# A change to a kernel

A Trainium2 kernel in raw Bass. Each change is traced through the code before it is run; then its result is given, and at the end why.

## The inputs

From the reference program:

~~~python
D_MODEL = 1024
BATCH = 1
SEQ = 512
DEPTH = 2
N_EVEN = (DEPTH + 1) // 2
N_ODD = DEPTH // 2
EPS = 1e-6
NEG_INF = -1e30
Q_BLOCK = 128
FOX_WIDTH = D_MODEL // 2
FOX_HEAD_DIM = 64
FOX_HEADS = FOX_WIDTH // FOX_HEAD_DIM
SC_WIDTH = D_MODEL - FOX_WIDTH
SC_GROUPS = SC_WIDTH // 64
SC_K = 3
AB_IN = 3 * FOX_WIDTH + FOX_HEADS + 3 * SC_WIDTH
LRU_WIDTH = D_MODEL
LRU_BW = 256
LRU_BLOCKS = LRU_WIDTH // LRU_BW
RG_CONV_K = 4
RG_C = 8.0
RG_MIN_RAD = 0.9
RG_MAX_RAD = 0.999
MEM_LEN = 256
MEM_HEADS = 4
MEM_HEAD_DIM = D_MODEL // MEM_HEADS
D_FF = ((8 * D_MODEL // 3 + 255) // 256) * 256
D_MIX = D_MODEL
POOL_WIDTH = D_MIX // 4
POOL_WINDOWS = (2, 4, 8, 16)
POOL_GROUP_DIM = POOL_WIDTH // len(POOL_WINDOWS)
NSA_WIDTH = D_MIX - POOL_WIDTH
N_Q_HEADS = 8
HEAD_DIM = NSA_WIDTH // N_Q_HEADS
N_KV_GROUPS = 2
HEADS_PER_GROUP = N_Q_HEADS // N_KV_GROUPS
KV_WIDTH = N_KV_GROUPS * HEAD_DIM
N_BRANCHES = 3
CMP_STRIDE = 16
CMP_BLOCK = 2 * CMP_STRIDE
SLC_BLOCK = 64
WINDOW = 512
def setup_inputs(seed=0):
    out = dict(first_inputs(seed))
    for name, value in second_inputs(seed + 1).items():
        if name != "x":
            out[name + "_2"] = value
    return out
def setup_inputs(seed=0):
    import zlib
    import numpy as np
    out = dict(_drawn_inputs(seed))
    spreads = {}
    factors = {'g_mix_post': 2.668,
     'g_cross_pre': 3.039,
     'g_cross_post': 2.722,
     'g_ffn_pre': 2.776,
     'g_ffn_post': 3.911,
     'c_conv_b': 3.164,
     'c_b_a': 39.359,
     'c_b_i': 8.0,
     'pool_scale_2': 22.623,
     'cmp_pos_k_2': 90.331,
     'cmp_k_w1_2': 2.841,
     'cmp_k_w2_2': 2.874,
     'cmp_pos_v_2': 33.072,
     'ln1_b_2': 3.445,
     'b_gate_2': 2.855}
    for name, (base, spread) in spreads.items():
        noise = np.random.default_rng([zlib.crc32(name.encode()), seed]).standard_normal(out[name].shape)
        drawn = base * np.exp(spread * noise) if base else spread * noise
        out[name] = jnp.asarray(drawn.astype(out[name].dtype))
    for name, factor in factors.items():
        out[name] = (out[name] * factor).astype(out[name].dtype)
    return out
~~~

## The kernel

This version passes the check below. Parts that the changes do not touch are left out, as marked.

~~~python
from contextlib import ExitStack
import numpy as np
import concourse.bass as bass
from concourse import mybir
F32 = mybir.dt.float32
F32R = mybir.dt.float32r
BF16 = mybir.dt.bfloat16
ALU = mybir.AluOpType
ACT = mybir.ActivationFunctionType
AX = mybir.AxisListType
S = 512
D = 1024
NT = 4
NK = 8
# ... lines 15 to 21 left out
NC_BLK = 31
# ... lines 23 to 26 left out
def shape_constants():
# ... lines 28 to 31 left out
    end = np.arange(NC_BLK)[None, None, :] * 16 + 31
# ... lines 33 to 39 left out
def packed_columns():
    head = lambda base, h: list(range(base + 96 * h, base + 96 * (h + 1)))
    order = list(range(256))
# ... lines 43 to 51 left out
class Count:
    def __init__(self, sem, by=1):
        self.sem, self.by, self.n, self.points, self.known = sem, by, 0, {}, False
# ... lines 55 to 63 left out
    def at(self, *point):
        return self.sem, self.points[point] if self.known else self.by
    def now(self):
        return self.sem, self.n
    def restart(self):
        self.n, self.known = 0, True
class Gate:
    def __init__(self, e):
        self.e, self.met = e, {}
    def wait_ge(self, sem, value):
        if self.met.get(sem.name, 0) < value:
            self.met[sem.name] = value
            self.e.wait_ge(sem, value)
# ... lines 77 to 151 left out
def build(nc, T, out):
    with ExitStack() as ctx:
# ... lines 154 to 157 left out
        X = sb("X", [128, NT, D])
        HT = sb("HT", [128, 2, NK, S], F32R)
# ... lines 160 to 163 left out
        BIG = sb("BIG", [128, 11264])
# ... lines 165 to 169 left out
        STAT = sb("STAT", [128, 96])
# ... lines 171 to 179 left out
        P = ctx.enter_context(nc.psum_tensor("P", [128, 8, 512], F32))
# ... lines 181 to 185 left out
        mm, ac, ve = counter("matmul_done"), counter("scalar_done"), counter("vector_done")
# ... lines 187 to 206 left out
        F_V = BIG[:, 8192:10240].rearrange("p (t n) -> p t n", t=NT)
        F_ON = BIG[:, 10240:11264].rearrange("p (a n) -> p a n", a=2)
# ... lines 209 to 227 left out
        L_CB, L_BA, L_BI = VC[:, 60:68], VC[:, 68:76], VC[:, 76:84]
        N_Q = BIG[0:96, 0:4096].rearrange("p (h n) -> p h n", h=8)
        N_K = BIG[0:96, 4096:6144].rearrange("p (z g n) -> p z g n", z=2, g=2)
        N_V = BIG[:, 6144:7680].rearrange("p (z t n) -> p z t n", z=2, t=NT)
# ... lines 232 to 235 left out
        N_ON = BIG[:, 7680:9216].rearrange("p (a n) -> p a n", a=2)
        N_TMP = BIG[:, 9216:9984]
# ... lines 238 to 247 left out
        rms = {"start": (False, True, 2), "fox": (True, True, 4), "x0": (True, True, 2), "f0": (True, True, 2),
               "lru": (True, True, 4), "x1": (True, True, 2), "f1": (True, False, 2)}
# ... lines 250 to 261 stand in the diff
                         sum=STAT[:, 16 + 4 * t + h:17 + 4 * t + h],
                         o=P[:, O_BANK[t % 2] + h // 2, (h % 2) * 256:(h % 2) * 256 + 256],
# ... lines 264 to 275 stand in the diff
        on_parts = {"f": (0, 4, F_ON), "x": (0, 8, X_ON), "n": (2, 6, N_ON)}
        where = {}
        def att_steps(s):
            items = items_of[s]()
            n = len(items)
            later = []
            for i in range(n + 3):
                if 0 <= i - 3 < n and items[i - 3]["last"]:
                    later.append((i + 2, i - 3))
                done = [j for at, j in later if at <= i or i == n + 2]
# ... lines 286 to 304 stand in the diff
            for t in range(NT):
                sp.dma_start(X[:, t, :], T["x"][0, tcol(t), :]).then_inc(x_in[t].sem, x_in[t].up("x"))
            for n, (_, src, p, k, w) in enumerate(units):
# ... lines 308 to 312 left out
            for t in range(NT):
                g.wait_ge(*ve.at("f5", "x", t))
            sp.dma_start(out[0].rearrange("(t p) n -> p t n", p=128), X[:, :, :]).then_inc(stored.sem, stored.up("out"))
            g.wait_ge(*stored.at("out"))
        def gpsimd(po):
# ... lines 318 to 351 left out
            for l in range(2):
                for part in range(3):
                    s = (f"f{2 + 2 * l}", f"n{l}", f"f{3 + 2 * l}")[part]
                    before = ("f1", "f2", "n0", "f3", "f4", "n1")[3 * l + part]
                    g.wait_ge(*(mm.at(s, "t", 63) if part == 1 else ve.at(before, "x", 3)))
                    gain(0, s, T[("ln1_g_2", "ln2_g_2", "ln3_g_2")[part]][l])
                    gain(1, s, T[("ln1_b_2", "ln2_b_2", "ln3_b_2")[part]][l])
        def tensor(pe):
# ... lines 360 to 362 left out
            def room(b, *until):
                for count, point in held[b]:
                    g.wait_ge(*count.at(*point))
                held[b] = list(until)
                return b
# ... lines 368 to 376 left out
            def tr(o, i, n=128):
                return pe.transpose(o, i, IDENT[0:n, 0:n])
            def take(name):
                n = U[name]
                _, _, _, k, w = units[n]
# ... lines 382 to 390 left out
            def turn(s, t):
# ... lines 392 to 399 left out
            def first_feats(names, prev, points, until):
                g.wait_ge(*ve.at(prev, "lo", 1, 1))
                turns[ALL] = 4
                for lo, hi in ((0, 256), (256, 512)):
# ... lines 404 to 407 left out
                    for i in range(4):
                        w = take(names[i // 2])
                        c = 128 * (i % 2)
                        b = room(i, until[i]) if not lo else i
# ... lines 412 to 414 left out
                        last.then_inc(mm.sem, mm.up(*(points[i] if lo else ("half", *points[i]))))
                for name in names:
                    drop(name)
                for i in range(4):
                    where[points[i]] = i
            def out_proj(s, nk, operand, points, plain=False):
                names = down_units(s, nk)
                groups = [[k] for k in range(0, nk - 4, 2)] + [[nk - 4, nk - 2]]
                for group in groups:
                    last_group = len(group) == 2
                    for t in range(NT):
                        if group[0] == 0:
                            room(2 * t, (ve, (s, "yfree", t)))
                            room(2 * t + 1, (ve, (s, "yfree", t)))
                        for k0 in group:
                            w = take(names[k0 // 2])
                            for j in range(2):
                                k = k0 + j
                                g.wait_ge(*points(k))
                                lh, ll = operand(k)
                                for half in range(2):
                                    c = slice(half * 512, half * 512 + 512)
                                    last = mm3(P[:, 2 * t + half, :], lh[:, tcol(t)], ll[:, tcol(t)], w[0][:, j, c],
                                               w[1][:, j, c], k == 0, k == nk - 1)
                        if last_group:
                            last.then_inc(mm.sem, mm.up(s, "y", t))
                            if t >= 2 and not plain:
                                turn(s, t - 2)
                    if not last_group:
                        last.then_inc(mm.sem, mm.up(s, "group", group[0]))
# ... lines 445 to 456 stand in the diff
                    if a:
# ... lines 458 to 462 left out
                        kx = a["kext"]
                        for j, (l, r) in enumerate(a["qk"]):
                            last = pe.matmul(P[:, b, 0:kx], l, r, start=j == 0, stop=j == len(a["qk"]) - 1 and a["diag"] is None)
                        if a["diag"] is not None:
                            d0 = a["diag"]
                            last = pe.matmul(P[:, b, d0:d0 + 128], IDB, CAUSB, start=False, stop=True)
                        last.then_inc(mm.sem, mm.up(s, "s", i))
                    if b_:
                        j0 = i - 2
                        b = pick(tbank, (ve if j0 % 2 else ac, (s, "tc", j0)))
                        where[s, "t", j0] = b
                        g.wait_ge(*ac.at(s, "e", j0))
# ... lines 475 to 485 stand in the diff
                            last = pe.matmul(c_["o"], PTB[j0 % NP][:, j * 128:(j + 1) * 128], c_["v"][j], start=j == 0, stop=j == nj - 1)
                        last.then_inc(mm.sem, mm.up(s, "o", j0))
                    for it in ends:
                        if s[0] == "n" and not it["br"]:
                            continue
                        t, (k0, nk, on) = it["t"], on_parts[s[0]]
                        g.wait_ge(*ve.at(s, "on", "x", t))
                        for j0 in range(0, nk, 4):
# ... lines 494 to 501 stand in the diff
                    g.wait_ge(*ve.at("mem", l, t))
                    for half in range(2):
                        b = pick(ALL, (ve, ("mem", l, "lo", t, half)))
                        where["mem", l, t, half] = b
                        for j in range(4):
                            k = 4 * half + j
                            last = tr(P[:, b, j * 128:(j + 1) * 128], BC[:, t, k * 128:(k + 1) * 128])
                        last.then_inc(mm.sem, mm.up("mem", l, "T", t, half))
            def start():
                g.wait_ge(*consts_in.at("consts"))
                turn("start", 0)
                turn("start", 1)
                g.wait_ge(*small_in.at("all"))
                room(0, (ve, ("vectors",)))
                tr(P[:, 0, 0:96], BIG[0:96, 0:128], 96).then_inc(mm.sem, mm.up("vectors"))
                room(1, (ve, ("positions",)))
                for i in range(4):
                    last = tr(P[0:96, 1, i * 32:(i + 1) * 32], BIG[0:32, 128 + 96 * i:224 + 96 * i], 32)
                last.then_inc(mm.sem, mm.up("positions"))
            def fox():
# ... lines 522 to 553 left out
                vb = [pick(ALL, (ve, ("fox", "v", t))) for t in range(NT)]
                for t in range(NT):
                    where["fox", "v", t] = vb[t]
                for k0 in (0, 4):
                    w = take(("fox", "v", k0))
                    for k in range(4):
                        for t in range(NT):
                            last = mm3(P[:, vb[t], :], HT[:, 0, k0 + k, tcol(t)], HT[:, 1, k0 + k, tcol(t)], w[0][:, k, :],
                                       w[1][:, k, :], k0 + k == 0, k0 + k == 7)
                    last.then_inc(mm.sem, mm.up("fox", "v", k0))
                    drop(("fox", "v", k0))
                attend("fox", [ac.at("fox", "qk", 7), ve.at("fox", "qk", 7), cum_in.at("q"), ve.at("fox", "v", 3)])
                g.wait_ge(*ve.at("fox", "olo", 3, 0))
                out_proj("fox", 8, ht_operand, lambda k: ve.at("fox", "ybs", k - 4) if k >= 4 else ve.at("fox", "olo", 3, 0), plain=True)
            def cross(l):
                s, prev = f"x{l}", ("fox", "lru")[l]
                turns[ALL] = 0
                g.wait_ge(*ve.at("mem", l, "lo", 1, 1))
                mt = lambda k: (MT[:, 0, k, :], MT[:, 1, k, :])
# ... lines 573 to 579 left out
                for t in range(NT):
                    turn(prev, t)
                for t in range(4):
                    room(t, (ve, (s, "v", t)))
# ... lines 584 to 594 left out
                for c in range(4):
                    w = take((s, "q", c))
                    for j in range(2):
                        i = 2 * c + j
                        b = where[s, "q", i] = pick(ALL, (ac, (s, "q", i)))
                        feat(w, 128 * j, 128, b, (s, "q", i))
                    drop((s, "q", c))
                attend(s, [ac.at(s, "q", 7), ve.at(s, "v", 3)])
                out_proj(s, 8, ht_operand, lambda k: ve.at(s, "olo", 3, 4))
            def ffn(s, prev):
                slot = lambda k: (RB4[:, 0, k, :], RB4[:, 1, k, :]) if k < 4 else (H4(0, (k - 4) % NK), H4(1, (k - 4) % NK))
                for i in range(11):
                    if i == 0:
                        first_feats([(s, "g", 0), (s, "u", 0)], prev, [(s, "g", 0), (s, "g", 1), (s, "u", 0), (s, "u", 1)],
                                    [(ac, (s, "g", 0)), (ac, (s, "g", 1)), (ve, (s, "act", 0)), (ve, (s, "act", 1))])
                        continue
                    for name, count, point in (("g", ac, "g"), ("u", ve, "act")):
                        w = take((s, name, i))
                        for j in range(2):
                            f = 2 * i + j
                            b = where[s, name, f] = pick(ALL, (count, (s, point, f)))
                            feat(w, 128 * j, 128, b, (s, name, f))
                        drop((s, name, i))
                out_proj(s, 22, slot, lambda k: ve.at(s, "slot", k))
            def lru():
                first_feats([("lru", "u", 0), ("lru", "u", 1)], "f0", [("lru", "u", i) for i in range(4)],
                            [(ac, ("lru", "us", i)) for i in range(4)])
                for n in range(4):
                    if 0 < n < 3:
# ... lines 624 to 643 left out
                    for j in range(2):
                        i = 2 * n + j
                        b = where["lru", "g", i] = pick(ALL, (ac, ("lru", "g", i)))
                        feat(w, 128 * j, 128, b, ("lru", "g", i))
                    drop(("lru", "g", n))
                out_proj("lru", 8, ht_operand, lambda k: ve.at("lru", "ys", k), plain=True)
            def nsa(l, prev):
                s = f"n{l}"
                kc_until = lambda i: (ac, (s, "kc", i))
                first_feats([(s, "c", 0), (s, "q", 0)], prev, [(s, "c", 0), (s, "c", 1), (s, "q", 0), (s, "q", 1)],
                            [(ac, (s, "kc", 0)), (ac, (s, "kc", 1)), (ac, (s, "q", 0)), (ac, (s, "q", 1))])
# ... lines 655 to 659 left out
                def compress(z):
                    b = where[s, "cmp", z] = pick(ALL, (ac, (s, "gh", z)))
                    g.wait_ge(*ve.at(s, "blk", z))
                    for j0 in (0, 16):
                        w = take((s, "w1", z, j0))
                        for j in range(16):
                            jj = j0 + j
                            last = mm3(P[0:96, b, 0:62], w[0][:, j, :], w[1][:, j, :], N_BR[:, 0, jj], N_BR[:, 1, jj],
                                       jj == 0, jj == 31)
                        last.then_inc(mm.sem, mm.up(s, "cmp", z, j0))
                        drop((s, "w1", z, j0))
# ... lines 671 to 712 left out
                for i in range(2):
                    b = where[s, "pool", i] = pick(ALL, (ve, (s, "yp", i)))
                    g.wait_ge(*ve.at(s, "pooled", i))
                    pe.matmul(P[:, b, :], PW[:, l, i, :], N_R[:, i, :], start=True, stop=True).then_inc(mm.sem, mm.up(s, "pool", i))
                def scores(t):
                    b = where[s, "cs", t] = pick((2, 3), (ve, (s, "s8", t)))
                    g.wait_ge(*ve.at(s, "second", 1))
                    g.wait_ge(*ac.at(s, "q", 5))
                    for h in range(8):
                        gg = h // 4
                        last = pe.matmul(P[:, b, h * 31:(h + 1) * 31], N_Q[:, h, tcol(t)], N_KCMP[:, gg * 31:(gg + 1) * 31],
                                         start=True, stop=True)
                    last.then_inc(mm.sem, mm.up(s, "cs", t))
                def cmp_turn(t):
                    for q in range(2):
                        b = where[s, "ct", t, q] = pick((4, 5), (ac, (s, "cpt", t, q)))
                        g.wait_ge(*ve.at(s, "p8", t))
                        for hh in range(4):
# ... lines 731 to 754 stand in the diff
            cross(0)
            ffn("f0", "x0")
            lru()
# ... lines 758 to 776 left out
        for z, name in enumerate(("cmp_pos_k_2", "cmp_pos_v_2")):
# ... lines 778 to 791 left out
        def scalar(a):
            g = Gate(a)
            def hi(n):
                _, _, p, k, w = units[n]
# ... lines 796 to 802 left out
            def fn(o, i, f, *point, **kw):
# ... lines 804 to 811 left out
            def turn(s, t):
# ... lines 813 to 817 left out
            def norm_tile(s, t, between=None):
# ... lines 819 to 848 left out
                fn(z, z, ACT.Identity, s, "xh", t, scale=col(2), bias=col(3))
            def down(s, nk, prepare=None, plain=False):
# ... lines 851 to 856 left out
                for t in range(NT):
                    if t >= 2 and not plain:
                        turn(s, t - 2)
                    norm_tile(s, t, (lambda: after(names[-2])) if t == NT - 1 else None)
                if plain:
                    after(names[-1])
            def attend(s, hook=None):
                items = items_of[s]()
                for i, it, b_, c_, ends in att_steps(s):
                    if hook:
                        hook(i)
                    if it:
                        kx = it["kext"]
# ... lines 870 to 879 stand in the diff
                        g.wait_ge(*mm.at(s, "t", j))
                        if j >= NP:
                            g.wait_ge(*mm.at(s, "o", j - NP))
                        a.copy(PTB[j % NP][:, 0:kx], P[:, where[s, "t", j], 0:kx]).then_inc(ac.sem, ac.up(s, "tc", j))
                    for it in ends:
                        if s[0] == "n" and not it["br"]:
                            continue
                        t, (k0, nk, _) = it["t"], on_parts[s[0]]
                        for j0 in range(0, nk, 4):
                            m = min(4, nk - j0)
                            g.wait_ge(*mm.at(s, "O", t, j0))
                            ps = P[:, where[s, "O", t, j0], 0:m * 128].rearrange("p (j n) -> p j n", j=m)
                            a.copy(HT[:, 0, k0 + j0:k0 + j0 + m, tcol(t)], ps).then_inc(ac.sem, ac.up(s, "ohi", t, j0))
            def memory_stats(l, junk):
                for t in range(2):
                    g.wait_ge(*mem_in.at(l))
                    s1, s2 = STAT[:, 88 + t:89 + t], STAT[:, 90 + t:91 + t]
                    fn(junk, BC[:, t, :], ACT.Square, accum_out=s1)
                    g.wait_ge(*ac.now())
                    fn(s2, s1, ACT.Ln, scale=1.0 / D, bias=EPSC[:, 0:1])
# ... lines 900 to 930 left out
            def fox():
# ... lines 932 to 941 left out
                        a.copy(F_C[j], P[:, where["fox", "c", i], :]).then_inc(ac.sem, ac.up("fox", "c", i))
# ... lines 943 to 963 left out
                        a.mul(dst, ps, 0.125).then_inc(ac.sem, ac.up("fox", "qk", i))
                    else:
                        g.wait_ge(*ve.at("fox", "yb", 3))
                        a.copy(dst, ps).then_inc(ac.sem, ac.up("fox", "qk", i))
# ... lines 968 to 972 left out
                for i in range(4):
                    g.wait_ge(*mm.at("fox", "v", 4))
                    g.wait_ge(*ve.at("fox", "yb", i))
                    a.copy(H4(0, 4 + i), F_YB[:, i, :]).then_inc(ac.sem, ac.up("fox", "ybs", i))
                g.wait_ge(*ve.at("fox", "ybs", 3))
# ... lines 978 to 999 left out
            def ffn(s, prev):
                slot = lambda k: RB4[:, 0, k, :] if k < 4 else H4(0, (k - 4) % NK)
# ... lines 1002 to 1004 left out
                def prepare(k):
# ... lines 1006 to 1012 left out
                    a.copy(slot(k), ACTS[:, k, :]).then_inc(ac.sem, ac.up(s, "slot", k))
# ... lines 1014 to 1031 left out
            def lru():
# ... lines 1033 to 1035 left out
                def inputs(n):
                    q = n % 2
                    for j in range(2):
# ... lines 1039 to 1044 left out
                        a.copy(L_US[:, j, 3:515], P[:, where["lru", "u", i], :]).then_inc(ac.sem, ac.up("lru", "us", i))
# ... lines 1046 to 1048 left out
                        fn(L_UC[:, q, j, :], L_US[:, j, 3:515], ACT.Identity, "lru", "uc", i, scale=L_CW[:, 3, i:i + 1],
                           bias=L_CB[:, i:i + 1])
# ... lines 1051 to 1053 left out
                        a.copy(L_UR[:, q, 0, j, :], L_UC[:, q, j, :]).then_inc(ac.sem, ac.up("lru", "ur", i))
# ... lines 1055 to 1096 left out
                for i in range(NK):
                    g.wait_ge(*mm.at("lru", "g", 7))
                    g.wait_ge(*ve.at("lru", "y", i))
                    a.copy(H4(0, i), L_Y[:, i, :]).then_inc(ac.sem, ac.up("lru", "ys", i))
# ... lines 1101 to 1103 left out
            def nsa(l, prev):
# ... lines 1105 to 1109 left out
                def head(name, i, whole, part, point, by=None):
# ... lines 1111 to 1113 left out
                    if by:
                        a.mul(whole, ps[0:96, :], by).then_inc(ac.sem, ac.up())
                        a.mul(part[j:j + 32, :], ps[96:128, :], by).then_inc(ac.sem, ac.up(s, point, i))
                    else:
                        a.copy(whole, ps[0:96, :]).then_inc(ac.sem, ac.up())
                        a.copy(part[j:j + 32, :], ps[96:128, :]).then_inc(ac.sem, ac.up(s, point, i))
# ... lines 1120 to 1163 left out
                fn(GT[:, :, :], GT[:, :, :], ACT.Sigmoid, s, "gt")
                a.preload_act_table_set("natural_log_exp_and_others")
                for i in range(2):
                    g.wait_ge(*mm.at(s, "pool", i))
                    fn(H4(0, i), P[:, where[s, "pool", i], :], ACT.Copy, s, "yp", i, scale=VC[:, 92 + 2 * l + i:93 + 2 * l + i])
                def scores(t):
                    g.wait_ge(*ve.at(s, "s8m", t))
                    fn(N_S8, N_S8, ACT.Exp, s, "e8", t)
                def cmp_turn(t):
# ... lines 1173 to 1188 stand in the diff
            start()
            fox()
# ... lines 1191 to 1201 left out
        def vector(v):
            g = Gate(v)
            def lo(n):
                _, _, p, k, w = units[n]
# ... lines 1206 to 1212 left out
            def tt(o, x, y, op, *point):
                v.tensor_tensor(o, x, y, op).then_inc(ve.sem, ve.up(*point))
# ... lines 1215 to 1227 left out
            def turn(s, t):
# ... lines 1229 to 1245 left out
            def norm_tile(s, t, between=None):
# ... lines 1247 to 1269 left out
                v.scalar_tensor_tensor(
                    out=z.rearrange("p (a n) -> p a n", a=2), in0=X[:, t, :].rearrange("p (a n) -> p a n", a=2), scalar=ALPHA,
                    in1=ybank(t), op0=ALU.mult, op1=ALU.add, accum_out=col(0)).then_inc(ve.sem, ve.up(s, "yfree", t))
                g.wait_ge(*ve.now())
                ts(col(1), col(0), -1.0 / D, None, ALU.mult, None, s, "mu", t)
# ... lines 1275 to 1278 left out
                g.wait_ge(*ac.at(s, "rs", t))
                tt(col(3), col(1), col(2), ALU.mult, s, "nb", t)
            def down(s, nk, prepare=None, plain=False):
# ... lines 1282 to 1287 left out
                for t in range(NT):
                    if t >= 2 and not plain:
                        turn(s, t - 2)
                    norm_tile(s, t, (lambda: after(names[-2])) if t == NT - 1 else None)
                if s not in rms:
                    affine(s, NT - 1)
                elif rms[s][1]:
# ... lines 1295 to 1311 stand in the diff
                        kx = b_["kext"]
                        g.wait_ge(*mm.at(s, "t", j))
# ... lines 1314 to 1319 stand in the diff
                        if s[0] == "n" and not it["br"]:
                            continue
                        t, (k0, nk, _) = it["t"], on_parts[s[0]]
                        for j0 in range(0, nk, 4):
                            m = min(4, nk - j0)
                            ps = P[:, where[s, "O", t, j0], 0:m * 128].rearrange("p (j n) -> p j n", j=m)
                            ks = slice(k0 + j0, k0 + j0 + m)
                            g.wait_ge(*ac.at(s, "ohi", t, j0))
                            rest(HT[:, 1, ks, tcol(t)], ps, HT[:, 0, ks, tcol(t)], s, "olo", t, j0)
            def memory_stats(l):
                for t in range(2):
                    g.wait_ge(*ac.at("mem", l, t))
                    ts(BC[:, t, :], BC[:, t, :], STAT[:, 88 + t:89 + t], None, ALU.mult, None, "mem", l, t)
# ... lines 1333 to 1367 left out
            def fox():
# ... lines 1369 to 1401 left out
                v.tensor_tensor_scan(c8, o8, l8, 0.0, ALU.mult, ALU.add).then_inc(ve.sem, ve.up())
# ... lines 1403 to 1407 left out
                for i in range(8):
# ... lines 1409 to 1411 left out
                    if i < 4:
                        g.wait_ge(*ve.at("fox", "cum"))
                        g.wait_ge(*cum_in.at("k"))
                        ts(dst, ps, 0.125, None, ALU.mult, None, "fox", "qk", i)
# ... lines 1416 to 1423 left out
                for t in range(NT):
                    g.wait_ge(*mm.at("fox", "v", 4))
                    cp(F_V[:, t, :], P[:, where["fox", "v", t], :], "fox", "v", t)
                for i in range(4):
                    g.wait_ge(*ac.at("fox", "ybs", i))
                    rest(H4(1, 4 + i), F_YB[:, i, :], H4(0, 4 + i), "fox", "ybs", i)
                def finish(it, j):
                    t = it["t"]
                    rs = STAT[:, 48 + 8 * t:56 + 8 * t]
                    g.wait_ge(*ac.at("fox", "e", j))
# ... lines 1434 to 1442 stand in the diff
                down("fox", 8, plain=True)
            def cross(l):
# ... lines 1445 to 1447 left out
                for t in range(NT):
                    turn(prev, t)
# ... lines 1450 to 1457 left out
                def finish(it, j):
                    t = it["t"]
                    b0 = it["obanks"][0]
                    rs = STAT[:, 48 + 4 * t:52 + 4 * t]
                    g.wait_ge(*ac.at(s, "e", j))
                    v.reciprocal(rs, STAT[:, 16 + 4 * t:20 + 4 * t]).then_inc(ve.sem, ve.up())
                    g.wait_ge(*ve.now())
                    g.wait_ge(*mm.at(s, "o", j))
                    if t >= 2:
                        g.wait_ge(*mm.at(s, "O", t - 2, 4))
# ... lines 1468 to 1473 left out
            def ffn(s, prev, scale):
                slot = lambda z, k: RB4[:, z, k, :] if k < 4 else H4(z, (k - 4) % NK)
# ... lines 1476 to 1478 left out
                def prepare(k):
                    if k < 22:
                        g.wait_ge(*ac.at(s, "slot", k))
# ... lines 1482 to 1498 left out
            def lru():
# ... lines 1500 to 1516 left out
                def gates(n):
# ... lines 1518 to 1540 left out
                    for j in range(2):
                        g.wait_ge(*ve.now())
                        v.tensor_tensor_scan(L_RG[:, j, :], L_AG[:, j, :], L_IG[:, j, :], 0.0, ALU.mult,
                                             ALU.add).then_inc(ve.sem, ve.up("lru", "h", 2 * n + j))
# ... lines 1545 to 1562 left out
                for i in range(NK):
                    g.wait_ge(*ac.at("lru", "ys", i))
# ... lines 1565 to 1568 left out
            def nsa(l, prev):
# ... lines 1570 to 1643 left out
                for t in range(NT):
                    b = where[s, "v", t]
                    g.wait_ge(*mm.at(s, "v", t))
                    tt(GT[:, t, :], P[:, b, 384:408], BG[:, l, :], ALU.add, s, "gt", t)
# ... lines 1648 to 1650 left out
                for i in range(2):
                    g.wait_ge(*ac.at(s, "yp", i))
                    sc = VC[:, 92 + 2 * l + i:93 + 2 * l + i]
                    stt(H4(1, i), P[:, where[s, "pool", i], :], sc, H4(0, i).bitcast(F32), ALU.mult, ALU.subtract, s, "yp", i)
                gates = lambda t, br: GT[:, t, :].rearrange("p (h c) -> p h c", c=3)[:, :, br]
                ov = lambda b0: P[:, b0:b0 + 2, 0:384].rearrange("p b (h d) -> p b h d", h=4)
                wv = lambda w8: w8.rearrange("p (b h) -> p b h", b=2).unsqueeze(3).broadcast_to([128, 2, 4, 96])
                ov4 = lambda ap: ap.rearrange("p (b h d) -> p b h d", b=2, h=4)
                m8 = STAT[:, 0:8]
# ... lines 1660 to 1667 stand in the diff
                    tt(N_S8, P[:, where[s, "cs", t], 0:248].rearrange("p (h n) -> p h n", h=8),
                       CADD[:, t, :].unsqueeze(1).broadcast_to([128, 8, 31]), ALU.add, s, "s8", t)
                    g.wait_ge(*ve.now())
                    v.tensor_reduce(m8, N_S8, AX.X, ALU.max).then_inc(ve.sem, ve.up())
                    g.wait_ge(*ve.now())
                    tt(N_S8, N_S8, m8.unsqueeze(2).broadcast_to([128, 8, 31]), ALU.subtract, s, "s8m", t)
                def cmp_norm(t):
                    g.wait_ge(*ac.at(s, "e8", t))
                    tt(N_S8, N_S8, CMUL[:, t, :].unsqueeze(1).broadcast_to([128, 8, 31]), ALU.mult, s, "p8", t)
                    g.wait_ge(*ve.now())
                    v.tensor_reduce(m8, N_S8, AX.X, ALU.add).then_inc(ve.sem, ve.up())
                    g.wait_ge(*ve.now())
                    ts(m8, m8, 1e-30, None, ALU.max, None)
                    g.wait_ge(*ve.now())
                    v.reciprocal(m8, m8).then_inc(ve.sem, ve.up())
                    g.wait_ge(*ve.now())
# ... lines 1684 to 1698 stand in the diff
                    g.wait_ge(*ac.at(s, "gt"))
# ... lines 1700 to 1718 stand in the diff
            cross(0)
            ffn("f0", "x0", 1.0)
# ... lines 1721 to 1736 left out
        def _(eng):
            tensor(eng)
        @block.scalar
        def _(eng):
            scalar(eng)
        @block.vector
        def _(eng):
            vector(eng)
        @block.gpsimd
        def _(eng):
            gpsimd(eng)
        @block.sync
        def _(eng):
# ... lines 1750 to 1772 left out
~~~

## The check

Each version is built for the chip and then run in the instruction-level simulator with its race detector on. The run must end, and the outputs must be finite and agree with the reference within bounds. A version can fail by a data race, a semaphore race, a deadlock, NaN or inf, wrong values, a read of memory that it has not written, or a refusal by the build. The simulator fills memory that was never written with NaN and refuses most reads of bytes that still belong to an earlier tile.

## Change 1, to the kernel above

~~~diff
--- before.py
+++ after.py
@@ -250,12 +250,21 @@
         norm_buf = [XN[:, 0, :], XN[:, 1, :], BIG[:, 9216:10240], BIG[:, 10240:11264]]
         turn_src = lambda s, t: norm_buf[t % rms[s][2]] if s in rms and rms[s][1] else X[:, t, :]
         O_BANK = [0, 6]
-        N_OB = lambda br: O_BANK[1 - br]
+        lane = lambda t: 1 if t >= 2 else 0
+        turn_before = {3: None, 0: None, 2: 3, 1: 0}
+        cmp_before = {3: 0, 1: 3, 2: 1}
+        def two_lanes(parts):
+            short = [(t, part, h) for t in (0, 1) for part in parts for h in range(8)]
+            long = [(t, part, h) for t in (3, 2) for part in parts for h in range(8)]
+            order = short[:4]
+            for a, b in zip(long[:-4], short[4:]):
+                order += [a, b]
+            return order + long[-4:]
         def fox_items():
-            return [dict(t=t, h=h, kext=128 * (t + 1), diag=128 * t, first=h == 0, last=h == 7, obanks=(t % 2,),
+            return [dict(t=t, h=h, kext=128 * (t + 1), diag=128 * t, first=h == 0, last=h == 7, obanks=(lane(t),),
                          qk=[(F_QA[0:66, h, tcol(t)], F_KA[0:66, h, 0:128 * (t + 1)])],
-                         sum=STAT[:, 16 + 8 * t + h:17 + 8 * t + h], o=P[:, t % 2, h * 64:(h + 1) * 64],
-                         v=[F_V[:, j, h * 64:(h + 1) * 64] for j in range(t + 1)]) for t in range(NT) for h in range(8)]
+                         sum=STAT[:, 16 + 8 * t + h:17 + 8 * t + h], o=P[:, lane(t), h * 64:(h + 1) * 64],
+                         v=[F_V[:, j, h * 64:(h + 1) * 64] for j in range(t + 1)]) for t, _, h in two_lanes((0,))]
         def cross_items():
             return [dict(t=t, h=h, kext=256, diag=None, first=h == 0, last=h == 3, obanks=(O_BANK[t % 2], O_BANK[t % 2] + 1),
                          qk=[(X_Q[:, 2 * h + j, tcol(t)], X_K[:, 2 * h + j, :]) for j in range(2)],
@@ -264,12 +273,12 @@
                          v=[X_V[:, j, h * 256:(h + 1) * 256] for j in range(2)]) for t in range(NT) for h in range(4)]
         def nsa_items():
             return [dict(t=t, br=br, h=h, kext=128 * (t + 1), diag=128 * t, first=h == 0, last=h == 7,
-                         obanks=(N_OB(br), N_OB(br) + 1),
+                         obanks=(O_BANK[lane(t)], O_BANK[lane(t)] + 1),
                          qk=[(N_Q[:, h, tcol(t)], N_K[:, br, h // 4, 0:128 * (t + 1)])],
-                         sum=STAT[:, 16 + 16 * (t % 2) + 8 * br + h:17 + 16 * (t % 2) + 8 * br + h],
-                         o=P[:, N_OB(br) + h // 4, (h % 4) * 96:(h % 4) * 96 + 96],
+                         sum=STAT[:, 16 + 16 * lane(t) + 8 * br + h:17 + 16 * lane(t) + 8 * br + h],
+                         o=P[:, O_BANK[lane(t)] + h // 4, (h % 4) * 96:(h % 4) * 96 + 96],
                          v=[N_V[:, br, j, (h // 4) * 96:(h // 4) * 96 + 96] for j in range(t + 1)])
-                    for t in range(NT) for br in range(2) for h in range(8)]
+                    for t, br, h in two_lanes((0, 1))]
         items_of = {"fox": fox_items, "x0": cross_items, "x1": cross_items, "n0": nsa_items, "n1": nsa_items}
         s_banks = {"f": (2, 3, 4), "x": (2, 3), "n": (2, 3)}
         t_banks = {"f": (5, 6, 7), "x": (4, 5), "n": (4, 5)}
@@ -286,19 +295,12 @@
                 later = [x for x in later if x[1] not in done]
                 yield (i, items[i] if i < n else None, items[i - 2] if 0 <= i - 2 < n else None,
                        items[i - 3] if 0 <= i - 3 < n else None, [items[j] for j in done])
-        def nsa_hook(i):
-            if i in (1, 3, 5):
-                return [({1: "norm", 3: "turn", 5: "out"}[i], 0)]
-            t, j = divmod(i, 16)
-            if j == 7 and t + 1 < NT:
-                return [("scores", t + 1)]
-            if j == 8 and t + 1 < NT:
-                return [("norm", t + 1)]
-            if j == 0 and 0 < t < NT:
-                return [("turn", t)]
-            if j == 4 and 0 < t < NT:
-                return [("out", t)]
-            return []
+        def nsa_hook(i, late=False):
+            if late:
+                return {15: 0, 22: 3, 47: 1, 54: 2}.get(i)
+            return {1: ("norm", 0), 5: ("turn", 0), 16: ("scores", 3), 17: ("norm", 3), 19: ("turn", 3),
+                    40: ("scores", 1), 41: ("norm", 1), 43: ("turn", 1), 48: ("scores", 2), 49: ("norm", 2),
+                    51: ("turn", 2)}.get(i)
         def sync(sp):
             g = Gate(sp)
             sp.dma_start(CST[:, :], T["consts"]).then_inc(consts_in.sem, consts_in.up("consts"))
@@ -445,12 +447,10 @@
                     for k0 in group:
                         drop(names[k0 // 2])
             ht_operand = lambda k: (H4(0, k), H4(1, k))
-            def attend(s, ready, hook=None):
+            def attend(s, ready, hook=None, late=None):
                 sbank, tbank = s_banks[s[0]], t_banks[s[0]]
                 items = items_of[s]()
-                index = {id(it): i for i, it in enumerate(items)}
                 g_ready = list(ready)
-                n = 0
                 for i, a, b_, c_, ends in att_steps(s):
                     if hook:
                         hook(i)
@@ -475,11 +475,14 @@
                         for j in range(b_["kext"] // 128):
                             last = tr(P[:, b, j * 128:(j + 1) * 128], PB[j0 % NP][:, j * 128:(j + 1) * 128])
                         last.then_inc(mm.sem, mm.up(s, "t", j0))
+                    if late:
+                        late(i)
                     if c_:
                         j0 = i - 3
                         if c_["first"]:
+                            end = next(j for j in range(j0, len(items)) if items[j]["last"] and items[j]["t"] == c_["t"])
                             for b in c_["obanks"]:
-                                room(b, (ve, (s, "on", j0 + (3 if s[0] == "x" else 7))))
+                                room(b, (ve, (s, "on", end)))
                         g.wait_ge(*(ve if j0 % 2 else ac).at(s, "tc", j0))
                         nj = c_["kext"] // 128
                         for j in range(nj):
@@ -494,8 +497,9 @@
                             m = min(4, nk - j0)
                             b = pick(tbank, (ve, (s, "olo", t, j0)))
                             where[s, "O", t, j0] = b
+                            q = lane(t) if s[0] in "fn" else t % 2
                             for j in range(m):
-                                last = tr(P[:, b, j * 128:(j + 1) * 128], on[:, t % 2, (j0 + j) * 128:(j0 + j + 1) * 128])
+                                last = tr(P[:, b, j * 128:(j + 1) * 128], on[:, q, (j0 + j) * 128:(j0 + j + 1) * 128])
                             last.then_inc(mm.sem, mm.up(s, "O", t, j0))
             def memory_turn(l):
                 for t in range(2):
@@ -731,24 +735,26 @@
                             last = tr(P[0:31, b, hh * 128:(hh + 1) * 128], N_S8[:, 4 * q + hh, :])
                         last.then_inc(mm.sem, mm.up(s, "ct", t, q))
                 def cmp_out(t):
-                    room(0, (ve, (s, "co", t)))
-                    room(1, (ve, (s, "co", t)))
+                    b0 = O_BANK[lane(t)]
+                    room(b0, (ve, (s, "co", t)))
+                    room(b0 + 1, (ve, (s, "co", t)))
                     g.wait_ge(*ac.at(s, "cpt", t, 1))
                     for h in range(8):
-                        last = pe.matmul(P[:, h // 4, (h % 4) * 96:(h % 4) * 96 + 96],
+                        last = pe.matmul(P[:, b0 + h // 4, (h % 4) * 96:(h % 4) * 96 + 96],
                                          N_CPT[:, h // 4, (h % 4) * 128:(h % 4 + 1) * 128], N_VCMP[:, h // 4, :],
                                          start=True, stop=True)
                     last.then_inc(mm.sem, mm.up(s, "co", t))
                 def hook(i):
-                    for part, t in nsa_hook(i):
-                        if part == "scores":
-                            scores(t)
-                        if part == "turn":
-                            cmp_turn(t)
-                        if part == "out":
-                            cmp_out(t)
+                    part, t = nsa_hook(i) or ("", 0)
+                    if part == "scores":
+                        scores(t)
+                    if part == "turn":
+                        cmp_turn(t)
+                def late(i):
+                    if nsa_hook(i, True) is not None:
+                        cmp_out(nsa_hook(i, True))
                 scores(0)
-                attend(s, [ac.at(s, "q", 5), ve.at(s, "k", 2), ve.at(s, "v", 3)], hook)
+                attend(s, [ac.at(s, "q", 5), ve.at(s, "k", 2), ve.at(s, "v", 3)], hook, late)
                 out_proj(s, 8, ht_operand, lambda k: ve.at(s, "yp", 1) if k < 2 else ve.at(s, "olo", 3, 4))
             start()
             fox()
@@ -870,10 +876,10 @@
                         g.wait_ge(*ve.at(s, "m", i))
                         if i >= NP:
                             g.wait_ge(*mm.at(s, "t", i - NP))
-                        if s[0] == "n" and it["t"] >= 2:
-                            g.wait_ge(*ve.at(s, "rs", it["t"] - 2, it["br"]))
+                        if s[0] == "n" and turn_before[it["t"]] is not None:
+                            g.wait_ge(*ve.at(s, "rs", turn_before[it["t"]], it["br"]))
                         fn(PB[i % NP][:, 0:kx], P[:, where[s, "s", i], 0:kx], ACT.Exp, s, "e", i,
-                           bias=STAT[:, 80 + it["h"]:81 + it["h"]], accum_out=it["sum"])
+                           bias=STAT[:, 80 + i % 8:81 + i % 8], accum_out=it["sum"])
                     if b_ and i % 2 == 0:
                         j = i - 2
                         kx = b_["kext"]
@@ -1173,16 +1179,16 @@
                     for q in range(2):
                         g.wait_ge(*mm.at(s, "ct", t, q))
                         if t:
-                            g.wait_ge(*mm.at(s, "co", t - 1))
+                            g.wait_ge(*mm.at(s, "co", cmp_before[t]))
                         else:
                             g.wait_ge(*mm.at(s, "pool", 1))
                         a.copy(N_CPT[:, q, :], P[0:31, where[s, "ct", t, q], :]).then_inc(ac.sem, ac.up(s, "cpt", t, q))
                 def hook(i):
-                    for part, t in nsa_hook(i):
-                        if part == "scores":
-                            scores(t)
-                        if part == "turn":
-                            cmp_turn(t)
+                    part, t = nsa_hook(i) or ("", 0)
+                    if part == "scores":
+                        scores(t)
+                    if part == "turn":
+                        cmp_turn(t)
                 scores(0)
                 attend(s, hook)
                 down(s, 8)
@@ -1295,17 +1301,16 @@
                     scaled(s, NT - 1)
                 if plain:
                     after(names[-1])
-            def attend(s, finish, hook=None):
+            def attend(s, finish, hook=None, late=None):
                 for i, it, b_, c_, ends in att_steps(s):
                     if hook:
                         hook(i)
                     if it:
-                        h, kx = it["h"], it["kext"]
+                        kx = it["kext"]
                         g.wait_ge(*mm.at(s, "s", i))
-                        per = 4 if s[0] == "x" else 8
-                        if i >= per:
-                            g.wait_ge(*ac.at(s, "e", i - per))
-                        v.tensor_reduce(STAT[:, 80 + h:81 + h], P[:, where[s, "s", i], 0:kx], AX.X, ALU.max,
+                        if i >= 8:
+                            g.wait_ge(*ac.at(s, "e", i - 8))
+                        v.tensor_reduce(STAT[:, 80 + i % 8:81 + i % 8], P[:, where[s, "s", i], 0:kx], AX.X, ALU.max,
                                         negate=True).then_inc(ve.sem, ve.up(s, "m", i))
                     if b_ and i % 2:
                         j = i - 2
@@ -1314,6 +1319,8 @@
                         if j >= NP:
                             g.wait_ge(*mm.at(s, "o", j - NP))
                         cp(PTB[j % NP][:, 0:kx], P[:, where[s, "t", j], 0:kx], s, "tc", j)
+                    if late:
+                        late(i)
                     if c_ and c_["last"]:
                         finish(c_, i - 3)
                     for it in ends:
@@ -1434,9 +1441,10 @@
                     v.reciprocal(rs, STAT[:, 16 + 8 * t:24 + 8 * t]).then_inc(ve.sem, ve.up())
                     g.wait_ge(*ve.now())
                     g.wait_ge(*mm.at("fox", "o", j))
-                    if t >= 2:
-                        g.wait_ge(*mm.at("fox", "O", t - 2, 0))
-                    tt(F_ON[:, t % 2, :].rearrange("p (h d) -> p h d", h=8), P[:, t % 2, :].rearrange("p (h d) -> p h d", h=8),
+                    if turn_before[t] is not None:
+                        g.wait_ge(*mm.at("fox", "O", turn_before[t], 0))
+                    q = lane(t)
+                    tt(F_ON[:, q, :].rearrange("p (h d) -> p h d", h=8), P[:, q, :].rearrange("p (h d) -> p h d", h=8),
                        rs.unsqueeze(2).broadcast_to([128, 8, 64]), ALU.mult, "fox", "on", j)
                     ve.name("fox", "on", "x", t)
                 attend("fox", finish)
@@ -1660,8 +1668,8 @@
                 def scores(t):
                     g.wait_ge(*mm.at(s, "cs", t))
                     if t:
-                        g.wait_ge(*mm.at(s, "ct", t - 1, 1))
-                        g.wait_ge(*ve.at(s, "co", t - 1))
+                        g.wait_ge(*mm.at(s, "ct", cmp_before[t], 1))
+                        g.wait_ge(*ve.at(s, "co", cmp_before[t]))
                     else:
                         g.wait_ge(*mm.at(s, "pool", 1))
                         g.wait_ge(*ve.at(s, "yp", 1))
@@ -1684,15 +1692,18 @@
                     g.wait_ge(*ac.at(s, "gt"))
                     tt(m8, m8, gates(t, 0), ALU.mult, s, "w", t)
                 def cmp_out(t):
+                    on = N_ON[:, lane(t), :]
                     g.wait_ge(*mm.at(s, "co", t))
                     g.wait_ge(*ve.at(s, "w", t))
-                    if t >= 2:
-                        g.wait_ge(*mm.at(s, "O", t - 2, 4))
-                    tt(ov4(N_ON[:, t % 2, :]), ov(0), wv(m8), ALU.mult, s, "co", t)
+                    tt(ov4(N_TMP), ov(O_BANK[lane(t)]), wv(m8), ALU.mult, s, "co", t)
+                    g.wait_ge(*ve.now())
+                    tt(on, on, N_TMP, ALU.add)
+                    g.wait_ge(*ve.now())
                 def finish(it, j):
-                    t, br = it["t"], it["br"]
-                    c = 48 + 16 * (t % 2) + 8 * br
+                    t, br, q = it["t"], it["br"], lane(it["t"])
+                    c = 48 + 16 * q + 8 * br
                     w8 = STAT[:, c:c + 8]
+                    on = N_ON[:, q, :]
                     g.wait_ge(*ac.at(s, "e", j))
                     v.reciprocal(w8, STAT[:, c - 32:c - 24]).then_inc(ve.sem, ve.up(s, "rs", t, br))
                     g.wait_ge(*ve.now())
@@ -1700,19 +1711,26 @@
                     tt(w8, w8, gates(t, 1 + br), ALU.mult)
                     g.wait_ge(*ve.now())
                     g.wait_ge(*mm.at(s, "o", j))
-                    tt(ov4(N_TMP), ov(N_OB(br)), wv(w8), ALU.mult, s, "on", j)
+                    if br:
+                        tt(ov4(N_TMP), ov(O_BANK[q]), wv(w8), ALU.mult, s, "on", j)
+                        g.wait_ge(*ve.now())
+                        tt(on, on, N_TMP, ALU.add, s, "on", "x", t)
+                        return
+                    if turn_before[t] is not None:
+                        g.wait_ge(*mm.at(s, "O", turn_before[t], 4))
+                    tt(ov4(on), ov(O_BANK[q]), wv(w8), ALU.mult, s, "on", j)
                     g.wait_ge(*ve.now())
-                    tt(N_ON[:, t % 2, :], N_ON[:, t % 2, :], N_TMP, ALU.add, *((s, "on", "x", t) if br else ()))
                 def hook(i):
-                    for part, t in nsa_hook(i):
-                        if part == "scores":
-                            scores(t)
-                        if part == "norm":
-                            cmp_norm(t)
-                        if part == "out":
-                            cmp_out(t)
+                    part, t = nsa_hook(i) or ("", 0)
+                    if part == "scores":
+                        scores(t)
+                    if part == "norm":
+                        cmp_norm(t)
+                def late(i):
+                    if nsa_hook(i - 1, True) is not None:
+                        cmp_out(nsa_hook(i - 1, True))
                 scores(0)
-                attend(s, finish, hook)
+                attend(s, finish, hook, late)
                 down(s, 8)
             start()
             fox()
~~~

### Trace

1. The hunks, in order.
- `two_lanes`, `fox_items`, `nsa_items`: new item order. Lane 0 (t 0, 1) uses O bank 0 (fox), or 0 and 1 (nsa). Lane 1 (t 3, 2) uses bank 1, or 6 and 7. The nsa STAT sum columns follow the lane.
- `nsa_hook`: new step tables, with a second table for `late`.
- Tensor `attend`: `late` runs before the output matmuls, `end` is searched for, and the lane indexes `on`.
- Tensor `cmp_out`: its banks follow the lane.
- Scalar: the "rs" wait uses `turn_before`, the bias column is `80 + i % 8`, and the "co" wait uses `cmp_before`.
- Vector `attend`: the STAT 80..87 ring, and `late` after the "tc" copy and before `finish`.
- Fox and nsa `finish`, `scores`, `cmp_out`: F_ON and N_ON by lane, N_TMP, and waits through the two maps.

2. Order for fox. `short` and `long` have 16 entries each. Items 0..3 are t0 h0..3, then item 4+2k is `long[k]` and 5+2k is `short[4+k]` for k 0..11, and 28..31 are `long[12..15]`: 32 in all. t0 ends at 11, t3 covers 4..18, t1 covers 13..27 and t2 covers 20..31. Output matmuls for item j run at step j+3.

3. Order for nsa, 64 items. t0 br0 ends at 11 and t0 br1 covers 13..27. t3 br0 is 4..18 and t3 br1 is 20..34. t1 br0 is 29..43 and t1 br1 is 45..59. t2 br0 is 36..50 and t2 br1 is 52..63.

4. Can two accumulations share a live O bank? The search for `end` at j0=4 in fox gives 18, and at j0=13 gives 27. For nsa j0=0 it gives 11, since item 11 is the first "last" with t=0. For cross it gives j0+3, as before. The next `room` on lane 0 waits for "on" 11, and vector emits that in `finish` at step 14. The next first item of that lane (13) has its output matmul at step 16. The `(ve, (s, "on", end))` hold closes it.

5. The bias ring. Vector writes STAT 80+i%8 for item i after `ac.at(s, "e", i - 8)`. Scalar reads 80+i%8 after `ve.at(s, "m", i)`. Items i and i-8 are the only neighbours in a column, so this closes for all three kinds of attention, and cross now uses eight columns with the matching wait.

6. Sums and reciprocals in nsa. Lane 0 uses 16..31 and lane 1 uses 32..47, with reciprocals at 48..79. t1 br0 overwrites the columns of t0 br0, and scalar waits for "rs" (0, 0), produced at step 14, before step 29. t2 waits for t3's. Both come earlier in vector's program than they are needed.

7. F_ON reuse. t1 finishes at step 30 and waits for "O" (0, 0), issued by tensor at step 16. t2 finishes at step 34 and waits for "O" (3, 0), issued at 23. Both close.

8. Who closes the fox reads of HT in `out_proj`? The unchanged wait is `ve.at("fox", "olo", 3, 0)`. Vector now emits olo 3 at step 23, olo 1 at 32 and olo 2 at 34. Tile 2 is therefore no longer covered by that wait. Tile 1 is covered: `room(1, ...)` waits for "on" 31, which vector emits after olo 1. For tile 2, `room(5)` covers olo 2 only if O(2) took bank 5. With 36 picks over (5, 6, 7) starting at 5 it would take bank 7. The `pick` lines and the `take` wait on the weight's low part are left out, and the latter may be a later vector count. A race on HT[:, :, 0:4, tcol(2)] is possible, not proved. The nsa wait on `olo, 3, 4` has the same weakness.

9. Tensor's compressed outputs. `late` runs at 15, 22, 47 and 54. Step 15 lies between the last t0 br0 output (14) and the first br1 output (16). Step 22 lies between 21 and 23, 47 between 46 and 48, and 54 between 53 and 55. The placement on tensor is sound: `room(b0, (ve, (s, "co", t)))` first waits for "on" of br0, and the br1 `room` then waits for "co".

10. Vector's side of the same. Its `late` calls `cmp_out(nsa_hook(i - 1, True))`, so co 0 is emitted at i=16, co 3 at 23, co 1 at 48 and co 2 at 55. N_ON is first written by br0 `finish` at steps 14, 21, 46 and 53, so the added `tt(on, on, N_TMP, ALU.add)` reads written bytes.

11. Does every vector `scores` wait refer to something already emitted? `scores(3)` is called by `16: ("scores", 3)`. With `cmp_before[3] = 0` it does:
`g.wait_ge(*mm.at(s, "ct", cmp_before[t], 1))`
`g.wait_ge(*ve.at(s, "co", cmp_before[t]))`
The first is met by tensor's `cmp_turn(0)` at step 5. The second needs vector's own count for co 0. That count comes only from `tt(ov4(N_TMP), ov(O_BANK[lane(t)]), wv(m8), ALU.mult, s, "co", t)` in `cmp_out(0)`.

12. The order within step 16 on vector is `hook(i)`, then the `it` reduce, then the odd-step copy, then `late(i)`. So `hook(16)` reaches the wait for co 0, and `late(16)` holds the instruction that would raise it. Can another engine raise ve? `ve` is "vector_done", and its increments in the printed lines are on vector instructions. Can Gate skip the wait? `met` holds only values already waited for, and each earlier one was met by an earlier vector instruction, so it lies below co 0's value. The wait is emitted.

13. Does `at` return the real later value? After `restart`, `known` is true and `self.points[point]` holds the count recorded when co 0 was traced. That exceeds the count at `hook(16)`, because at least "m" 16 and the co multiply lie between. The vector stream stops there for ever. Tensor stops at step 16 in `room` for item 13, which also needs co 0, and scalar stops for want of m 16. The Trainium skill names an unsatisfiable set of semaphore waits among the usual causes of a kernel hang (Debugging Trainium Hangs), and this is one.

14. The old order as a comparison: "out" for t ran at 16t+4 and "scores" for t+1 at 16t+7, so co came first. In the new tables `scores(1)` at 40 needs co 3 from step 23, which is satisfied. `scores(2)` at 48 needs co 1, emitted by `late(48)` after `hook(48)`: the same self-wait again.

15. m8. The wait for co also protects STAT 0..7, which co 0 reads and `scores(3)` overwrites. It is a real dependence, so the tables themselves are in conflict.

16. Ranking. The self-wait at step 16 of n0 holds on every schedule. The missing cover of fox tile 2 is met earlier in time, but rests on omitted `pick` and `take` lines. If those lines leave it open, a race would be reported first. The forecast is a hang, with the vector engine waiting for its own later increment.

Verdict before the run: it deadlocks (chance of passing: 3 in 100).

### Result

The version failed with a data race.

~~~text
RaceCondition: Single-core race (core 0)
READ(HT) without proper synchronization with prior op WRITE(HT) which is Activation instruction #161, but this READ is only synchronized with Activation instructions through #160.
Prior Instruction I-18226 : ACT TensorCopy wait:S[matmul_done]>=141 out=[dt.float32r@HT_set+256:[[8192, 128], [512, 4], [1, 128]]] in=[dt.float32@P_set+3584:[[4096, 128], [1, 512]]]  update:S[scalar_done]++1
Current Instruction I-1159 :  PE Matmult out=[dt.float32@P_set+2048:[[4096, 128], [1, 512]]] in=[dt.float32r@WR_set+4096:[[12288, 128], [1, 512]], dt.float32r@HT_set+256:[[8192, 128], [1, 128]]] start_tensor_calc=True stop_tensor_calc=False tile_size=(128, 128) tile_position=(0, 0) 
~~~

## Trying a fix

Step 8 found it: scalar instruction 161 is tile 2's high copy from bank 7 (3584/512) into HT+256; the matmul into bank 4 reads it, covered through 160. Both projections must await tile 2's `olo`. Steps 11 to 14's self-wait is mended too.

~~~diff
--- before.py
+++ after.py
@@ -568,6 +568,6 @@
                     drop(("fox", "v", k0))
                 attend("fox", [ac.at("fox", "qk", 7), ve.at("fox", "qk", 7), cum_in.at("q"), ve.at("fox", "v", 3)])
-                g.wait_ge(*ve.at("fox", "olo", 3, 0))
-                out_proj("fox", 8, ht_operand, lambda k: ve.at("fox", "ybs", k - 4) if k >= 4 else ve.at("fox", "olo", 3, 0), plain=True)
+                g.wait_ge(*ve.at("fox", "olo", 2, 0))
+                out_proj("fox", 8, ht_operand, lambda k: ve.at("fox", "ybs", k - 4) if k >= 4 else ve.at("fox", "olo", 2, 0), plain=True)
             def cross(l):
                 s, prev = f"x{l}", ("fox", "lru")[l]
@@ -756,5 +756,5 @@
                 scores(0)
                 attend(s, [ac.at(s, "q", 5), ve.at(s, "k", 2), ve.at(s, "v", 3)], hook, late)
-                out_proj(s, 8, ht_operand, lambda k: ve.at(s, "yp", 1) if k < 2 else ve.at(s, "olo", 3, 4))
+                out_proj(s, 8, ht_operand, lambda k: ve.at(s, "yp", 1) if k < 2 else ve.at(s, "olo", 2, 4))
             start()
             fox()
@@ -1728,6 +1728,6 @@
                         cmp_norm(t)
                 def late(i):
-                    if nsa_hook(i - 1, True) is not None:
-                        cmp_out(nsa_hook(i - 1, True))
+                    if nsa_hook(i, True) is not None:
+                        cmp_out(nsa_hook(i, True))
                 scores(0)
                 attend(s, finish, hook, late)
~~~

Tile 2 ends last in both orders, so its `olo` count covers every earlier `ohi` and `olo`. Vector's `cmp_out` now runs at 15, 22, 47 and 54, each after the br0 `finish` one step earlier, and the first three before the `scores` that waits for it; tensor issues its matmuls in the same steps, after the scores and transposes vector needs first. The main risk is an omitted line that still takes tile 3 as the last one. A pass is likely. Chance of passing: 77 in 100.

The patched version passed the check.

The pass confirms the three edits together; no hunk was tested alone, and no chip ran the patched version. They cure the race and remove the self-wait. For nsa the "must" above is too strong. The wait on tile 3 alone is as weak as step 8 says, but `on_parts` puts the nsa heads at k of 2 or more. Before those, `out_proj` calls `room` on banks 4 and 5 in its first group, and tile 2's `O` picks come from those two banks and are held until `olo`. As far as the left-out `pick` lines keep that hold, the second hunk is a precaution. The last tile's count keeps the projection of finished tiles waiting for tile 2. In fox a wait per tile, with `t` passed to `points` and the wait before `out_proj` dropped, would order only a little less, since `room` on bank 1 waits for tile 2's "on" 31 all the same. Vector's `cmp_out` loses its one-step lag behind tensor; later "scores" entries in `nsa_hook` would keep it only if the "norm" entries at 17 and 49 moved too, since each step holds one entry.

## Why change 1 failed

A wait on one tile's count covers only what vector did, or had waited for, before raising it. In the passing kernel tiles ran 0, 1, 2, 3, so the tile 3 count came last and stood for all four; `two_lanes` makes tile 2 last. The Trainium skill's architecture page also calls unsynchronised access by parallel engines a real hazard. A chip could read stale HT; whether its timing would expose that is not run.

The trace in hindsight. Step 8 reached the place and worked out that the last pick would land in bank 7, but stopped at "possible, not proved". Step 16 ranked the nsa hang above it because the hang was certain in its own phase. Yet step 16 itself grants that the fox fault is met earlier. For t=2, `room(2 * t, ...)` and `room(2 * t + 1, ...)` touch only banks 4 and 5, so on that pick order nothing printed held the projection back. That evidence deserved first rank.

The self-wait of steps 11 to 14 stands on the printed lines, since `hook(16)` precedes `late(16)` and `hook(48)` precedes `late(48)`. No run showed it: the race stopped the first, and the patched version moves vector's `cmp_out` to steps 15 and 47, ahead of both.

Two details of those steps are wrong and change nothing in that conclusion. In step 13 scalar would stop earlier than at m 16: its own `hook(16)` calls `scores(3)`, which waits for `ve.at(s, "s8m", t)`, and vector emits that only after the wait for co 0. In step 14 the old "out" for t=0 ran at step 5, from `{1: "norm", 3: "turn", 5: "out"}`, and 16t+4 holds only for t of 1 or more; it still came before "scores" at 7. Step 15 also goes too far in its last clause: the passing patch leaves both tables of `nsa_hook` as they are, and the conflict lay in the `i - 1` of vector's `late`.

To carry over. When a change reorders tiles, check every wait that used one tile's count to stand for all of them, and rank a fault in an earlier phase by when the run meets it.
